# A change to a kernel

A Trainium2 kernel in raw Bass. Each change is traced through the code before it is run; then its result is given, and at the end why.

## The inputs

From the reference program:

~~~python
D_MODEL = 1024
BATCH = 1
SEQ = 1024
DEPTH = 2
GRID_W = 64
CTX_LEN = 256
EPS = 1e-6
NEG_INF = -1e30
HEAD_DIM = 64
N_Q_HEADS = (D_MODEL // 2) // HEAD_DIM
N_KV_HEADS = N_Q_HEADS // 4
Q_GROUP = N_Q_HEADS // N_KV_HEADS
WINDOW = 128
BLOCK = 128
ROPE_BASE = 10000.0
ATT_WIDTH = N_Q_HEADS * HEAD_DIM
KV_WIDTH = N_KV_HEADS * HEAD_DIM
GM_WIDTH = D_MODEL // 2
GM_GROUPS = 8
GM_GROUP_DIM = GM_WIDTH // GM_GROUPS
CHUNK = 128
Q_END = ATT_WIDTH
KV_END = Q_END + 2 * KV_WIDTH
IN_WIDTH = KV_END + 2 * GM_WIDTH
MIX_WIDTH = ATT_WIDTH + GM_WIDTH
POOL_SIZES = (2, 4, 8, 16)
POOL_GROUPS = len(POOL_SIZES)
POOL_GROUP_DIM = D_MODEL // POOL_GROUPS
D_FF_DENSE = 256 * ((8 * D_MODEL // 3 + 255) // 256)
N_EXPERTS = 8
TOP_K = 2
D_FF_EXPERT = 7 * D_MODEL // 2
N_EVEN = (DEPTH + 1) // 2
N_ODD = DEPTH // 2
kernel_name = "hybrid_window_gmlp_pool_moe_dit"
_drawn_inputs = setup_inputs
def setup_inputs(seed: int = 0) -> dict:
    key = jax.random.key(seed)
    ks = jax.random.split(key, 24)
    D = D_MODEL
    f32 = jnp.float32
    nrm = lambda k, shp, s: jax.random.normal(k, shp, f32) * s
    return {
        "x": nrm(ks[0], (BATCH, SEQ, D), 1.0),
        "c": nrm(ks[1], (BATCH, D), 1.0),
        "ctx": nrm(ks[2], (BATCH, CTX_LEN, D), 1.0),
        "c_ctx": nrm(ks[3], (D,), 1.0),
        "w_ada": nrm(ks[4], (DEPTH, D, 6 * D), D ** -0.5),
        "b_ada": nrm(ks[5], (DEPTH, 6 * D), 0.02),
        "w_in": nrm(ks[6], (N_EVEN, D, IN_WIDTH), D ** -0.5),
        "attn_sink": nrm(ks[7], (N_EVEN, N_Q_HEADS), 1.0),
        "gm_gain": 1.0 + nrm(ks[8], (N_EVEN, GM_WIDTH), 0.1),
        "gm_w_s": nrm(ks[9], (N_EVEN, GM_GROUPS, CHUNK, CHUNK), CHUNK ** -0.5),
        "gm_b_s": 1.0 + nrm(ks[10], (N_EVEN, GM_GROUPS, CHUNK), 0.1),
        "w_out": nrm(ks[11], (N_EVEN, MIX_WIDTH, D), MIX_WIDTH ** -0.5),
        "ffn_w_gate": nrm(ks[12], (N_EVEN, D, D_FF_DENSE), D ** -0.5),
        "ffn_w_up": nrm(ks[13], (N_EVEN, D, D_FF_DENSE), D ** -0.5),
        "ffn_w_down": nrm(ks[14], (N_EVEN, D_FF_DENSE, D), D_FF_DENSE ** -0.5),
        "pool_w": nrm(ks[15], (N_ODD, POOL_GROUPS, POOL_GROUP_DIM, POOL_GROUP_DIM), POOL_GROUP_DIM ** -0.5),
        "pool_scale": 1.0 + nrm(ks[16], (N_ODD, D), 0.1),
        "router_w": nrm(ks[17], (N_ODD, D, N_EXPERTS), D ** -0.5),
        "moe_w_gate": nrm(ks[18], (N_ODD, N_EXPERTS, D, D_FF_EXPERT), D ** -0.5),
        "moe_w_up": nrm(ks[19], (N_ODD, N_EXPERTS, D, D_FF_EXPERT), D ** -0.5),
        "moe_w_down": nrm(ks[20], (N_ODD, N_EXPERTS, D_FF_EXPERT, D), D_FF_EXPERT ** -0.5),
        "final_gain": 1.0 + nrm(ks[21], (D,), 0.1),
    }
def setup_inputs(seed=0):
    import zlib
    import numpy as np
    out = dict(_drawn_inputs(seed))
    spreads = {}
    factors = {'attn_sink': 31.127}
    for name, (base, spread) in spreads.items():
        noise = np.random.default_rng([zlib.crc32(name.encode()), seed]).standard_normal(out[name].shape)
        drawn = base * np.exp(spread * noise) if base else spread * noise
        out[name] = __import__('jax').numpy.asarray(drawn.astype(out[name].dtype))
    for name, factor in factors.items():
        out[name] = (out[name] * factor).astype(out[name].dtype)
    return out
~~~

## The kernel

This version passes the check below. Parts that the changes do not touch are left out, as marked.

~~~python
from contextlib import ExitStack
import numpy as np
import concourse.bass as bass
from concourse import mybir
P = 128
D = 1024
SEQ = 1024
CTX_LEN = 256
DEPTH = 2
GRID_W = 64
EPS = 1e-6
NEG_INF = -1e30
# ... lines 13 to 24 left out
TOP_K = 2
REST_VECTORS = [(0, v) for v in range(2, 6)] + [(1, v) for v in range(6)]
KD = D // P
TX = SEQ // P
# ... lines 29 to 31 left out
TOKENS = 512
TILES_PASS = TOKENS // P
ROUND = 16
WIDTHS = (128, 144, 160) + tuple(range(256, TOKENS + 1, ROUND))
MAX_PASSES = N_EXPERTS + (TOP_K * SEQ - N_EXPERTS) // TOKENS
MAX_PASSES_PAD = 16
SLOT_TILES = MAX_PASSES * TILES_PASS
LISTED_TILES = SLOT_TILES + TILES_PASS
def constants():
    f = np.float32
    out = {"ident": np.eye(P, dtype=f), "ones": np.ones((P, P), f)}
    axis = HEAD // 2
# ... lines 44 to 61 left out
    out["count_up"] = np.arange(MAX_PASSES_PAD, dtype=f)
    out["lanes"] = np.arange(P, dtype=f)
# ... lines 64 to 69 stand in the diff
    used = []
# ... lines 71 to 73 left out
    def sem(name):
        used.append(nc.alloc_semaphore(f"{phase}_{name}"))
        return used[-1]
    ctx.callback(clear)
    return sem
def modulation_phase(nc, mod, dram, keep):
    F, R = mybir.dt.float32, mybir.dt.float32r
    ACT, ALU = mybir.ActivationFunctionType, mybir.AluOpType
    ctx = ExitStack()
    with ctx:
        def sb(n, s, d=F):
            return ctx.enter_context(nc.sbuf_tensor(f"mod_{n}", s, d))
        def ps(n, s):
            bank = ctx.enter_context(nc.psum_tensor(f"mod_{n}_ps", [P, 512], F))
# ... lines 88 to 90 left out
        sem = phase_semaphores(nc, ctx, "mod")
# ... lines 92 to 100 left out
        sums = sb("sums", [P, TX + TC])
        mean = sb("mean", [P, TX + TC])
        root = sb("root", [P, TX + TC])
        rstd = sb("rstd", [P, TX + TC])
# ... lines 105 to 108 left out
        small_ld, x_ld = sem("small_ld"), [sem(f"x_ld{i}") for i in range(3)]
# ... lines 110 to 112 left out
        squared, rooted, dchain, normed = sem("squared"), sem("rooted"), sem("dchain"), sem("normed")
        turned, whole, rounded, split = sem("turned"), sem("whole"), sem("rounded"), sem("split")
        CHUNKS = 2 * D // 512
        GROUPS = [(0, 4, 0), (4, 4, 0), (TX, TC, 2)]
        block = ctx.enter_context(nc.Block())
# ... lines 118 to 130 left out
        def _(pool):
            x_tiles = mod["x"].rearrange("a (t p) d -> p (a t) d", p=P)
            pool.dma_start(x_sb[:, 0:4, :], x_tiles[:, 0:4, :]).then_inc(x_ld[0], 16)
            pool.dma_start(x_sb[:, 4:TX, :], x_tiles[:, 4:TX, :]).then_inc(x_ld[1], 16)
            pool.dma_start(x_sb[:, TX:TX + TC, :], mod["ctx"].rearrange("a (t p) d -> p (a t) d", p=P)).then_inc(x_ld[2], 16)
# ... lines 136 to 241 left out
    F, R = mybir.dt.float32, mybir.dt.float32r
# ... lines 243 to 245 left out
        def sb(n, s, d=F):
            return ctx.enter_context(nc.sbuf_tensor(f"proj_{n}", s, d))
# ... lines 248 to 252 left out
        sem = phase_semaphores(nc, ctx, "proj")
# ... lines 254 to 268 left out
        rounded, split, mm, turned, turned_out, ready, chain, squared = (
            sem(n) for n in ("rounded", "split", "mm", "turned", "turned_out", "ready", "chain", "squared"))
# ... lines 271 to 277 left out
        block = ctx.enter_context(nc.Block())
# ... lines 279 to 360 left out
            def link(ins):
                chain_n[0] += 1
                ins.then_inc(chain, 1)
                dve.wait_ge(chain, chain_n[0])
# ... lines 365 to 418 left out
        def _(pool):
            pool.wait_ge(turned_out, len(turns))
def attention_phase(nc, sink, w_ada, dram, keep):
    F, R = mybir.dt.float32, mybir.dt.float32r
    ACT, ALU, AX = mybir.ActivationFunctionType, mybir.AluOpType, mybir.AxisListType
    ctx = ExitStack()
    with ctx:
        def sb(n, s, d=F):
            return ctx.enter_context(nc.sbuf_tensor(f"att_{n}", s, d))
        def ps(n, s):
            return ctx.enter_context(nc.psum_tensor(f"att_{n}_ps", s, F))
        sem = phase_semaphores(nc, ctx, "att")
# ... lines 431 to 433 left out
        mask_r = sb("mask_r", [P, 3 * P], R)
# ... lines 435 to 442 stand in the diff
        sink_exp, sums, total, inverse = ([sb(f"{n}{i}", [P, 1]) for i in range(3)] for n in ("sink_exp", "sums", "total", "inverse"))
# ... lines 444 to 450 left out
        ld, made, scored, chain, minus_ok, exp_ok = (sem(n) for n in ("ld", "made", "scored", "chain", "minus", "exp"))
        turned, copied, valued, scaled, inverse_ok, written = (
            sem(n) for n in ("turned", "copied", "valued", "scaled", "inverse_ok", "written"))
# ... lines 454 to 457 left out
        block = ctx.enter_context(nc.Block())
        @block.sync
        def _(sp):
            sp.dma_start(prob[0][:, 0:3 * P], dram["mask"]).then_inc(ld, 16)
            sp.dma_start(sinks[:, :], sink[0, :].partition_broadcast(P)).then_inc(ld, 16)
            def load_mod(j):
                layer, vec = REST_VECTORS[j // 2]
                if j >= 2:
                    sp.wait_ge(summed, (j - 1) * KD // 2)
# ... lines 467 to 484 stand in the diff
# ... lines 485 to 537 left out
            def link(ins):
                chain_n[0] += 1
                ins.then_inc(chain, 1)
                dve.wait_ge(chain, chain_n[0])
# ... lines 542 to 623 left out
    F = mybir.dt.float32
# ... lines 625 to 627 left out
        def sb(n, s):
            return ctx.enter_context(nc.sbuf_tensor(f"rest_{n}", s, F))
        sem = phase_semaphores(nc, ctx, "rest")
        rows = [i for i, (layer, vec) in enumerate(REST_VECTORS) if vec < 3 or (layer, vec) == (1, 5)]
        columns = [i for i, (layer, vec) in enumerate(REST_VECTORS) if vec >= 3]
# ... lines 633 to 638 left out
        ld, row_mm, row_out, col_mm, biased, stored = (
            sem(n) for n in ("ld", "row_mm", "row_out", "col_mm", "biased", "stored"))
# ... lines 641 to 644 left out
        block = ctx.enter_context(nc.Block())
# ... lines 646 to 678 left out
        def _(act):
            for b in range(BLOCKS):
                act.wait_ge(raw_ld[b % 2], 16 * (b // 2 + 1))
                act.activation(keep["w_out_hi"][:, b * KB:(b + 1) * KB, :], raw[b % 2][:, :, :], ACT.Copy).then_inc(rounded, 1)
# ... lines 683 to 703 left out
    F, R = mybir.dt.float32, mybir.dt.float32r
# ... lines 705 to 707 left out
        def sb(n, s, d=F):
            return ctx.enter_context(nc.sbuf_tensor(f"mix_{n}", s, d))
# ... lines 710 to 714 left out
        sem = phase_semaphores(nc, ctx, "mix")
# ... lines 716 to 718 left out
        bias = sb("bias", [P, GM_GROUPS])
        gain = sb("gain", [P, GM])
        mean, root, rstd = sb("mean", [P, TX]), sb("root", [P, TX]), sb("rstd", [P, TX])
# ... lines 722 to 733 left out
        y_ps = [ps(f"y{i}", [P, 512]) for i in range(4)]
        ld, x_ld = sem("ld"), [sem(f"x_ld{i}") for i in range(2)]
        w_turned, w_copied, chain, rooted, v_ok, mixed, gm_ok = (
            sem(n) for n in ("w_turned", "w_copied", "chain", "rooted", "v_ok", "mixed", "gm_ok"))
        turned, cat_rounded, cat_split, y_mm, y_read, x_ok, squared, s_mean, s_root, s_rstd, x_normed = (
            sem(n) for n in ("turned", "cat_rounded", "cat_split", "y_mm", "y_read", "x_ok", "squared", "s_mean", "s_root",
                             "s_rstd", "x_normed"))
        x_st = [sem(f"x_st{i}") for i in range(2)]
        mean_ok = sem("mean_ok")
# ... lines 743 to 745 left out
        block = ctx.enter_context(nc.Block())
        x_tiles = gm["x"].rearrange("a (t p) d -> (a t) p d", p=P)
        @block.sync
        def _(sp):
            sp.dma_start(w_s[:, :, :], gm["w_s"].rearrange("a g t s -> t (a g) s")).then_inc(ld, 16)
            sp.dma_start(bias[:, :], gm["b_s"].rearrange("a g t -> t (a g)")).then_inc(ld, 16)
            sp.dma_start(gain[:, :], gm["gain"][0, :].partition_broadcast(P)).then_inc(ld, 16)
            for t in range(TX):
                if t >= 2:
                    sp.wait_ge(x_ok, t - 1)
                sp.dma_start(x_in[t % 2][:, :], x_tiles[t]).then_inc(x_ld[t % 2], 16)
        @block.gpsimd
        def _(pool):
            for t in range(TX):
                pool.wait_ge(x_normed, t + 1)
                pool.dma_start(dram["x2"][t * P:(t + 1) * P, :], x_new[t % 2][:, :]).then_inc(x_st[t % 2], 16)
                pool.dma_start(dram["xn"][t * P:(t + 1) * P, :], x_norm[t % 2][:, :]).then_inc(x_st[t % 2], 16)
            for i in range(2):
                pool.wait_ge(x_st[i], 32 * (TX // 2))
# ... lines 765 to 837 left out
            def link(ins):
                chain_n[0] += 1
                ins.then_inc(chain, 1)
                dve.wait_ge(chain, chain_n[0])
# ... lines 842 to 874 left out
            def norm(t):
                dve.wait_ge(squared, t + 1)
                dve.tensor_scalar(smean[:, t:t + 1], ssum[:, t:t + 1], 1.0 / D, EPS, ALU.mult, ALU.add).then_inc(s_mean, 1)
                dve.wait_ge(s_root, t + 1)
                dve.reciprocal(srstd[:, t:t + 1], sroot[:, t:t + 1]).then_inc(s_rstd, 1)
# ... lines 880 to 890 left out
    F = mybir.dt.float32
# ... lines 892 to 894 left out
        def sb(n, s, d=F):
            return ctx.enter_context(nc.sbuf_tensor(f"pool_{n}", s, d))
# ... lines 897 to 901 left out
        sem = phase_semaphores(nc, ctx, "pool")
        G = len(POOL_SIZES)
        GD = D // G
        band, edge, weights, x_norm = (keep[n] for n in ("pool_band", "pool_edge", "pool_weights", "xn_rows"))
        shift, scale, gate, scales = (sb(n, [P, D]) for n in ("shift", "scale", "gate", "scales"))
# ... lines 907 to 913 left out
        sums, root, rstd = (sb(n, [P, 2 * TX]) for n in ("sums", "root", "rstd"))
        eps = sb("eps", [P, 1])
        diff_ps = [ps(f"diff{i}", [P, 512]) for i in range(2)]
        turn_ps = [ps(f"turn{i}", [P, 4, P]) for i in range(2)]
        y_ps = [ps(f"y{i}", [P, 512]) for i in range(4)]
        turned, turned_out = sem("turned"), sem("turned_out")
        mod_ld, out_ld, x_st = (sem(n) for n in ("mod_ld", "out_ld", "x_st"))
        x_ld = [sem(f"x_ld{t}") for t in range(TX)]
        squared, rooted, ready = ([sem(f"{n}{i}") for i in range(2)] for n in ("squared", "rooted", "ready"))
        chain, eps_ok, scaled_ok, h_ok, diffed, copied, y_mm, y_read, x_ok, normed = (
            sem(n) for n in ("chain", "eps_ok", "scaled_ok", "h_ok", "diffed", "copied", "y_mm", "y_read", "x_ok", "normed"))
        block = ctx.enter_context(nc.Block())
        @block.sync
        def _(sp):
            for t in range(TX):
                sp.dma_start(x[:, t, :], dram["x2"][t * P:(t + 1) * P, :]).then_inc(x_ld[t], 16)
                if t == 0:
                    for i, to in enumerate((shift, scale)):
                        sp.dma_start(to[:, :], dram["pool_mod"][i, :].partition_broadcast(P)).then_inc(mod_ld, 16)
            sp.dma_start(gate[:, :], dram["pool_mod"][2, :].partition_broadcast(P)).then_inc(out_ld, 16)
            sp.dma_start(scales[:, :], pool_scale[0, :].partition_broadcast(P)).then_inc(out_ld, 16)
        @block.gpsimd
        def _(pool):
            for t in range(TX):
                pool.wait_ge(normed, t + 1)
                pool.dma_start(dram["x3"][t * P:(t + 1) * P, :], x[:, t, :]).then_inc(x_st, 16)
                pool.dma_start(dram["xn"][t * P:(t + 1) * P, :], x_norm[:, t, :]).then_inc(x_st, 16)
            pool.wait_ge(x_st, 32 * TX)
# ... lines 942 to 1011 left out
            def norm(t):
                act.wait_ge(x_ok, t + 1)
                sum_squares(1, t)
                act.wait_ge(ready[1], t + 1)
                act.activation(x_norm[:, t, :], x[:, t, :], ACT.Copy, scale=rstd[:, TX + t:TX + t + 1]).then_inc(normed, 1)
# ... lines 1017 to 1033 left out
            def link(ins):
                chain_n[0] += 1
                ins.then_inc(chain, 1)
                dve.wait_ge(chain, chain_n[0])
            def norm(which, t):
                i = which * TX + t
                dve.wait_ge(rooted[which], t + 1)
                dve.reciprocal(rstd[:, i:i + 1], root[:, i:i + 1]).then_inc(ready[which], 1)
                dve.wait_ge(ready[which], t + 1)
# ... lines 1043 to 1071 left out
def routing_phase(nc, router_w, dram, keep):
    F, I = mybir.dt.float32, mybir.dt.int32
    ACT, ALU, AX = mybir.ActivationFunctionType, mybir.AluOpType, mybir.AxisListType
    ctx = ExitStack()
    with ctx:
        def sb(n, s, d=F):
            return ctx.enter_context(nc.sbuf_tensor(f"route_{n}", s, d))
        def ps(n, s):
            bank = ctx.enter_context(nc.psum_tensor(f"route_{n}_ps", [P, 512], F))
# ... lines 1081 to 1083 left out
        sem = phase_semaphores(nc, ctx, "route")
        E = N_EXPERTS
        router = sb("router", [P, KD, E])
        before = sb("before", [P, P])
# ... lines 1088 to 1107 left out
        slot_f = sb("slot_f", [P, TOP_K, TX])
# ... lines 1109 to 1111 left out
        M = MAX_PASSES_PAD
        started, ended, here, part, counts = (sb(n, [P, M, E]) for n in ("started", "ended", "here", "part", "counts"))
# ... lines 1114 to 1122 stand in the diff
        turn_ps = [ps(f"turn{i}", [P, TOKENS]) for i in range(3)]
        logit_t_ps = [ps(f"logit_t{g}", [P, TOKENS]) for g in range(2)]
        logit_ps = ps("logit", [P, TX, E])
# ... lines 1126 to 1134 stand in the diff
        def _(sp):
            sp.dma_start(router[:, :, :], router_w.rearrange("a (k p) e -> p (a k) e", p=P)).then_inc(router_ld, 16)
            for to, name in ((before[:, :], "before"), (ones[:, :], "ones"), (keep["tokens"][:, :], "tokens")):
                sp.dma_start(to, dram[name]).then_inc(ld, 16)
            sp.dma_start(expert_of[:, :], dram["count_up"][0:E].partition_broadcast(P)).then_inc(ld, 16)
# ... lines 1140 to 1145 stand in the diff
        def _(pe):
# ... lines 1147 to 1166 left out
            for t in range(TX):
# ... lines 1168 to 1182 stand in the diff
            for i in range(2 * KD):
                k = i % KD
                act.wait_ge(turned, i + 1)
                act.activation(h[i][:, :], turn_ps[i % 3][:, :], ACT.Identity, scale=keep["moe_cols"][:, 0, k:k + 1],
                               bias=keep["moe_cols"][:, 1, k:k + 1]).then_inc(h_ok, 1)
            act.wait_ge(gap_ok, 1)
            act.activation(gap_exp[:, :], gap[:, :], ACT.Exp).then_inc(exp_ok, 1)
        @block.vector
        def _(dve):
            chain_n = [0]
            def link(ins):
                chain_n[0] += 1
                ins.then_inc(chain, 1)
                dve.wait_ge(chain, chain_n[0])
            def over_tiles(ap):
                return ap.unsqueeze(1).to_broadcast([P, TX, E])
            for g in range(2):
# ... lines 1200 to 1206 stand in the diff
                m = dve.max(best[:, t, :], logits[:, t, :])
# ... lines 1208 to 1221 left out
            dve.tensor_tensor(keep["weight"][:, 1, :], gap_exp[:, :], keep["weight"][:, 0, :], ALU.mult)
# ... lines 1223 to 1246 left out
            link(dve.scalar_tensor_tensor(slots[:, :, :], over_tiles(starts[:, :]), float(TOKENS), ranks[:, :, :],
                                          ALU.mult, ALU.add))
# ... lines 1249 to 1265 stand in the diff
            def by_expert(ap):
                return ap.unsqueeze(1).to_broadcast([P, M, E])
# ... lines 1268 to 1278 left out
            link(dve.tensor_tensor(above[:, :, :], count[:, :].unsqueeze(2).to_broadcast([P, M, len(WIDTHS)]),
                                   width_of[:, :].unsqueeze(1).to_broadcast([P, M, len(WIDTHS)]), ALU.is_gt))
            link(dve.reduce_sum(table_f[:, 1, :], above[:, :, :], AX.X))
# ... lines 1282 to 1288 stand in the diff
    ctx = ExitStack()
    with ctx:
        def sb(n, s, d=F):
            return ctx.enter_context(nc.sbuf_tensor(f"out_{n}", s, d))
# ... lines 1293 to 1306 stand in the diff
        def _(sp):
            sp.dma_start(gain[:, :], final_gain.partition_broadcast(P)).then_inc(ld, 16)
            for t in range(TX):
                sp.dma_start(x[:, t, :], dram["x3"][t * P:(t + 1) * P, :]).then_inc(x_ld[t], 16)
            rows = out.rearrange("a (t p) d -> (a t) p d", p=P)
            for t in range(TX):
                sp.wait_ge(done, t + 1)
# ... lines 1314 to 1347 stand in the diff
                if t >= 2:
# ... lines 1349 to 1361 stand in the diff
    gate_w, up_w, down_w = weights
    ctx = ExitStack()
    with ctx:
        def sb(n, s, d=F):
            return ctx.enter_context(nc.sbuf_tensor(f"{name}_{n}", s, d))
        def ps(n):
            return ctx.enter_context(nc.psum_tensor(f"{name}_{n}", [P, TOKENS], F))
# ... lines 1369 to 1371 left out
        sem = phase_semaphores(nc, ctx, name)
# ... lines 1373 to 1385 left out
        y_out = sb("y_out", [P, 2, D])
        g_ps = [ps(f"g{f}") for f in range(FB)]
        u_ps = [ps(f"u{f}") for f in range(FB)]
        y_ps = [ps(f"y{i}") for i in range(4)]
        x_ps = [g_ps[0], u_ps[0], g_ps[1], u_ps[1]]
        g_loaded, u_loaded, d_loaded = ([sem(f"{n}_ld{i}") for i in range(2)] for n in "gud")
        x_loaded, all_stored = (sem(n) for n in ("x_ld", "all_st"))
        aside_ld = sem("aside_ld") if aside else None
        y_stored = [sem(f"y_st{i}") for i in range(2)]
# ... lines 1395 to 1399 left out
        y_done, y_added, y_turned, y_left, y_right = (sem(n) for n in ("y_mm", "y_add", "y_t2", "y_l", "y_r"))
        gate_loaded = sem("gate_ld") if table is not None else None
        gate_all = y_t[:, 0:2, :].rearrange("p a b -> p (a b)")
        def few(width):
            return table is not None and width == P
        S0 = 0 if table is None else 16
# ... lines 1406 to 1411 stand in the diff
            if table is None:
# ... lines 1413 to 1507 left out
        def _(pool):
            pool.sem_inc(x_turned, X0)
            def fetch(p):
                pool.wait_ge(x_turned, p * KD + X0)
                for t in range(TILES_PASS):
                    rows_of(pool, p, t, x_rows[:, t, :]).then_inc(x_loaded, 16)
            def add_result(p):
                for t in range(TILES_PASS):
# ... lines 1516 to 1527 stand in the diff
            each_pass(pool, one_pass)
            if aside:
                pool.wait_ge(aside_ld, 16 * len(aside))
# ... lines 1531 to 1672 left out
        @block.scalar
# ... lines 1674 to 1682 stand in the diff
                act.activation(hi[par][:, :, :], raw[par][:, :, :], ACT.Copy).then_inc(rounded, 1)
# ... lines 1684 to 1726 left out
            def pass_of_few(p):
# ... lines 1728 to 1739 left out
                    step(c, parity(p, c), c < C - 1)
# ... lines 1741 to 1750 stand in the diff
                    return
                if table is not None:
                    act.sem_inc(gate_loaded, 16)
# ... lines 1754 to 1768 left out
                for t in range(TILES_PASS):
# ... lines 1770 to 1785 stand in the diff
            round_u(0, 0, 0)
# ... lines 1787 to 1790 left out
            for i in range(2):
                act.wait_ge(y_stored[i], ran * (TILES_PASS // 2) * 16 + S0)
            act.sem_inc(all_stored, 1)
# ... lines 1794 to 1799 stand in the diff
                dve.sem_inc(y_added, A0)
            dve.sem_inc(g_split, W0)
            dve.sem_inc(u_split, W0)
            dve.sem_inc(d_split, W0)
# ... lines 1804 to 1866 left out
            def pass_of_few(p):
# ... lines 1868 to 1881 left out
                dve.wait_ge(gate_loaded, (p + 1) * 16)
# ... lines 1883 to 1889 stand in the diff
            def one_pass(p, width, narrow):
# ... lines 1891 to 1893 left out
                cols = 2 * width if narrow else width
# ... lines 1895 to 1939 left out
                else:
                    dve.wait_ge(y_added, (p + 1) * C * KD + A0)
                    dve.sem_inc(y_whole, 1)
                tiles = -(-width // P)
# ... lines 1944 to 1950 stand in the diff
                rest_u(0, 0, 0)
# ... lines 1952 to 1956 left out
            each_width(dve, "dve", one_pass)
# ... lines 1958 to 1965 stand in the diff
        outer.enter_context(nc.allow_non_contiguous_dma(reason="small vectors and tables, one number to a partition"))
        def sb(stack, n, s, d=F):
            return stack.enter_context(nc.sbuf_tensor(n, s, d))
        keep = {
            "ident": sb(outer, "ident", [P, P]),
# ... lines 1971 to 1984 stand in the diff
            keep["c_silu"] = left.enter_context(nc.sbuf_tensor("c_silu", [P, 2, KD], F))
            with right:
# ... lines 1987 to 1996 left out
                keep["gate0"] = left.enter_context(nc.sbuf_tensor("gate0", [P, D], F))
                keep["att"] = left.enter_context(nc.sbuf_tensor("att", [P, Q_HEADS // 2, SEQ], F))
                with nc.sbuf_tensor("mod_sum", [P, len(REST_VECTORS), D], F) as keep["mod_sum"]:
# ... lines 2000 to 2005 left out
        def tile_rows(y):
            return lambda p, t: y[bass.ds((p * TILES_PASS + t) * P, P), :]
# ... lines 2008 to 2011 left out
        with pooling:
            for name, shape in (("pool_band", [P, groups, 3, P]), ("pool_edge", [P, groups, 2, P]),
                                ("pool_weights", [P, groups, wide // P, wide])):
                keep[name] = sb(pooling, name, shape)
# ... lines 2016 to 2022 stand in the diff
            pool_phase(nc, a["pool_scale"], keep["ident"], dram, keep)
            routing_phase(nc, a["router_w"], dram, keep)
        def slot_tile(pool, p, t, to):
            pool.tensor_copy(keep["token_now"][:, t:t + 1], keep["token_of"][:, bass.ds(p * TILES_PASS + t, 1)]).then_inc(picked, 1)
# ... lines 2027 to 2035 stand in the diff
# ... lines 2036 to 2043 left out
        return nc.dram_tensor(name, a.shape, mybir.dt.from_np(a.dtype), kind="ExternalInput").ap()
    for name in _INS:
        aps[name] = declare(f"in_{name}", np.ascontiguousarray(inputs[name]))
    for name, table in constants().items():
# ... lines 2048 to 2052 left out
~~~

## The check

Each version is built for the chip and then run in the instruction-level simulator with its race detector on. The run must end, and the outputs must be finite and agree with the reference within bounds. A version can fail by a data race, a semaphore race, a deadlock, NaN or inf, wrong values, a read of memory that it has not written, or a refusal by the build. The simulator fills memory that was never written with NaN and refuses most reads of bytes that still belong to an earlier tile. The race detector takes semaphore waits and drains, with what follows from them, as order. Queue order serves between TensorE's matmuls and transposes, except in the row-tile case below; on another engine it does not order a compute instruction's write after an earlier compute instruction's read, whatever the distance. It also counts as data races, when nothing orders them, two engines on one PSUM bank and 32-partition quadrant, reads included; two matmuls from different row tiles of one tiling mode into one bank and quadrant; and two Pool instructions in which different Q7 cores both read or both write the same 16 partitions, the cores being counted from each operand's start partition. A wait on an engine's compute instruction covers its earlier compute instructions. Most reads of SBUF or PSUM bytes last written under another tensor's name are refused, padding included.

## Change 1, to the kernel above

~~~diff
--- before.py
+++ after.py
@@ -64,6 +64,7 @@
     out["tile_starts"] = np.arange(LISTED_TILES + 1, dtype=f) * f(P)
     out["width_starts"] = np.array((0,) + WIDTHS[:-1], f)
     out["half_starts"] = (np.arange(TOKENS // ROUND) * 2 * ROUND).astype(f)
+    out["spare_starts"] = (SEQ + np.arange(LISTED_TILES) % TILES_PASS * P).astype(f)
     out["tokens"] = (np.arange(TX)[None, :] * P + np.arange(P)[:, None]).astype(np.int32)
     return {name: np.ascontiguousarray(a) for name, a in out.items()}
 def phase_semaphores(nc, ctx, phase):
@@ -435,8 +436,6 @@
         ident_r = sb("ident_r", [P, P], R)
         w_mod = [sb(f"w_mod{i}", [P, KD // 2, D]) for i in range(2)]
         w_mod_ld, summed = [sem(f"w_mod_ld{i}") for i in range(2)], sem("summed")
-        zeros = sb("zeros", [P, D // 2])
-        zeroed, cleared = sem("zeroed"), sem("cleared")
         sinks = sb("sinks", [P, Q_HEADS])
         top = sb("top", [P, Q_HEADS])
         minus = [sb(f"minus{i}", [P, Q_HEADS]) for i in range(2)]
@@ -467,18 +466,8 @@
                 rows = slice(j % 2 * D // 2, (j % 2 + 1) * D // 2)
                 sp.dma_start(w_mod[j % 2][:, :, :], w_ada[layer, rows, vec * D:(vec + 1) * D].rearrange("(k p) f -> p k f", p=P))\
                   .then_inc(w_mod_ld[j % 2], 16)
-            sp.wait_ge(zeroed, 1)
-            rows = dram["y"].rearrange("(a p c) (s d) -> a p (c s) d", p=P, c=TILES_PASS, s=2)
-            for i in range(max(len(REST_VECTORS), MAX_PASSES)):
-                if i < len(REST_VECTORS):
-                    load_mod(2 * i)
-                    load_mod(2 * i + 1)
-                if i < MAX_PASSES:
-                    sp.dma_start(rows[i], zeros[:, :].unsqueeze(1).to_broadcast([P, 2 * TILES_PASS, D // 2])).then_inc(cleared, 16)
-            sp.wait_ge(cleared, 16 * MAX_PASSES)
-        @block.gpsimd
-        def _(pool):
-            pool.memset(zeros[:, :], 0.0).then_inc(zeroed, 1)
+            for j in range(2 * len(REST_VECTORS)):
+                load_mod(j)
         @block.tensor
         def _(pe):
             def score(s):
@@ -1114,9 +1103,12 @@
         count, above, table_f = sb("count", [P, M]), sb("above", [P, M, len(WIDTHS)]), sb("table_f", [P, 2, M])
         width_of = sb("width_of", [P, len(WIDTHS)])
         half_of, halves = sb("half_of", [P, TOKENS // ROUND]), sb("halves", [P, E, TOKENS // ROUND])
+        spare_starts = sb("spare_starts", [P, LISTED_TILES])
         lanes, tile_starts = sb("lanes", [P, P]), sb("tile_starts", [P, LISTED_TILES + 1])
         from_tile = sb("from_tile", [P, TOP_K * TX, LISTED_TILES + 1])
-        in_tile = sb("in_tile", [P, TOP_K * TX, LISTED_TILES])
+        hot = sb("hot", [P, TOP_K * TX, LISTED_TILES])
+        in_tile = sb("in_tile", [P, TOP_K * TX, 2, LISTED_TILES])
+        above_lane = sb("above_lane", [P, TOP_K * TX])
         on_lane = sb("on_lane", [P, TOP_K * TX, P])
         tile_no, lane_no = sb("tile_no", [P, TOP_K * TX]), sb("lane_no", [P, TOP_K * TX])
         token_f = sb("token_f", [P, TX])
@@ -1126,9 +1118,9 @@
         rank_ps = ps("rank", [P, TX * E])
         total_ps = ps("total", [P, TX * E])
         list_ps = turn_ps[0]
-        ld, turned, h_ok, logit_mm, chain, exp_ok, either_ok, ranked, slots_ok, placed, listed = (
+        ld, turned, h_ok, logit_mm, chain, exp_ok, either_ok, ranked, placed, listed = (
             sem(n) for n in ("ld", "turned", "h_ok", "logit_mm", "chain", "exp_ok", "either_ok", "ranked",
-                             "slots_ok", "placed", "listed"))
+                             "placed", "listed"))
         gap_ok, logit_t_mm, logit_t_out, router_ld = (sem(n) for n in ("gap_ok", "logit_t_mm", "logit_t_out", "router_ld"))
         block = ctx.enter_context(nc.Block())
         @block.sync
@@ -1140,6 +1132,7 @@
             sp.dma_start(pass_of[:, :], dram["count_up"][0:M].partition_broadcast(P)).then_inc(ld, 16)
             sp.dma_start(width_of[:, :], dram["width_starts"].partition_broadcast(P)).then_inc(ld, 16)
             sp.dma_start(half_of[:, :], dram["half_starts"].partition_broadcast(P)).then_inc(ld, 16)
+            sp.dma_start(spare_starts[:, :], dram["spare_starts"].partition_broadcast(P)).then_inc(ld, 16)
             sp.dma_start(lanes[:, :], dram["lanes"].partition_broadcast(P)).then_inc(ld, 16)
             sp.dma_start(tile_starts[:, :], dram["tile_starts"].partition_broadcast(P)).then_inc(ld, 16)
         @block.tensor
@@ -1168,15 +1161,15 @@
                 pe.wait_ge(logit_t_out, t // 4 + 1)
                 m = pe.transpose(logit_ps[:, t, :], logits_t[:, t * P:(t + 1) * P], keep["ident"][0:E, 0:E])
             m.then_inc(logit_mm, 1)
-            pe.wait_ge(ld, 16 * 9)
+            pe.wait_ge(ld, 16 * 10)
             pe.wait_ge(either_ok, 1)
             flat = either[:, :, :].rearrange("p t e -> p (t e)")
             pe.matmul(rank_ps[:, :], before[:, :], flat, start=True, stop=True)
             pe.matmul(total_ps[:, :], ones[:, :], flat, start=True, stop=True).then_inc(ranked, 1)
             pe.wait_ge(placed, 1)
             for m in range(TOP_K * TX):
-                last = pe.matmul(list_ps[:, 0:LISTED_TILES], on_lane[:, m, :], in_tile[:, m, :], start=(m == 0),
-                                 stop=(m == TOP_K * TX - 1))
+                last = pe.matmul(list_ps[:, 0:2 * LISTED_TILES], on_lane[:, m, :],
+                                 in_tile[:, m, :, :].rearrange("p a l -> p (a l)"), start=(m == 0), stop=(m == TOP_K * TX - 1))
             last.then_inc(listed, 1)
         @block.scalar
         def _(act):
@@ -1200,7 +1193,7 @@
                 dve.wait_ge(logit_t_mm, g + 1)
                 dve.tensor_copy(logits_t[:, g * TOKENS:(g + 1) * TOKENS], logit_t_ps[g][0:E, :]).then_inc(logit_t_out, 1)
             dve.wait_ge(logit_mm, 1)
-            dve.wait_ge(ld, 16 * 9)
+            dve.wait_ge(ld, 16 * 10)
             dve.tensor_copy(token_f[:, :], keep["tokens"][:, :])
             link(dve.tensor_copy(logits[:, :, :], logit_ps[:, :, :]))
             for t in range(TX):
@@ -1249,17 +1242,21 @@
             for i in range(TOP_K):
                 link(dve.tensor_tensor(picked[:, :, :], slots[:, :, :], chosen[i][:, :, :], ALU.mult))
                 link(dve.reduce_sum(slot_f[:, i, :], picked[:, :, :], AX.X))
-            dve.tensor_copy(keep["slot"][:, :, :], slot_f[:, :, :]).then_inc(slots_ok, 1)
             M2, L = TOP_K * TX, LISTED_TILES
             slot_row = slot_f[:, :, :].rearrange("p i t -> p (i t)")
             link(dve.tensor_tensor(from_tile[:, :, :], slot_row.unsqueeze(2).to_broadcast([P, M2, L + 1]),
                                    tile_starts[:, :].unsqueeze(1).to_broadcast([P, M2, L + 1]), ALU.is_ge))
-            dve.tensor_tensor(in_tile[:, :, :], from_tile[:, :, 0:L], from_tile[:, :, 1:L + 1], ALU.subtract)
+            dve.tensor_tensor(hot[:, :, :], from_tile[:, :, 0:L], from_tile[:, :, 1:L + 1], ALU.subtract)
             link(dve.reduce_sum(tile_no[:, :], from_tile[:, :, 1:L + 1], AX.X))
             link(dve.scalar_tensor_tensor(lane_no[:, :], tile_no[:, :], float(-P), slot_row, ALU.mult, ALU.add))
-            for i in range(TOP_K):
-                dve.tensor_tensor(in_tile[:, i * TX:(i + 1) * TX, :], in_tile[:, i * TX:(i + 1) * TX, :],
-                                  token_f[:, :].unsqueeze(2).to_broadcast([P, TX, L]), ALU.mult)
+            dve.tensor_tensor(in_tile[:, :, 1, :], hot[:, :, :],
+                              keep["weight"][:, :, :].rearrange("p i t -> p (i t)").unsqueeze(2).to_broadcast([P, M2, L]), ALU.mult)
+            link(dve.tensor_tensor(above_lane[:, :].rearrange("p (i t) -> p i t", i=TOP_K),
+                                   token_f[:, :].unsqueeze(1).to_broadcast([P, TOP_K, TX]),
+                                   lane_no[:, :].rearrange("p (i t) -> p i t", i=TOP_K), ALU.subtract))
+            link(dve.tensor_tensor(in_tile[:, :, 0, :], above_lane[:, :].unsqueeze(2).to_broadcast([P, M2, L]),
+                                   spare_starts[:, :].unsqueeze(1).to_broadcast([P, M2, L]), ALU.subtract))
+            dve.tensor_tensor(in_tile[:, :, 0, :], in_tile[:, :, 0, :], hot[:, :, :], ALU.mult)
             dve.tensor_tensor(on_lane[:, :, :], lane_no[:, :].unsqueeze(2).to_broadcast([P, M2, P]),
                               lanes[:, :].unsqueeze(1).to_broadcast([P, M2, P]), ALU.is_equal).then_inc(placed, 1)
             by_pass = pass_of[:, :].unsqueeze(2).to_broadcast([P, M, E])
@@ -1282,7 +1279,9 @@
             link(dve.tensor_copy(table_f[:, 0, M - 1:M], ends[:, E - 1:E]))
             dve.tensor_copy(keep["table"][:, :, :], table_f[0:1, :, :])
             dve.wait_ge(listed, 1)
-            dve.tensor_copy(keep["token_of"][:, :], list_ps[:, 0:LISTED_TILES])
+            dve.scalar_tensor_tensor(keep["token_of"][:, :], list_ps[:, 0:LISTED_TILES], token_f[:, 0:1], spare_starts[:, :],
+                                     ALU.add, ALU.add)
+            dve.tensor_copy(keep["weight_of"][:, :], list_ps[:, LISTED_TILES:2 * LISTED_TILES])
 def output_phase(nc, final_gain, dram, keep, out):
     F = mybir.dt.float32
     ACT, ALU = mybir.ActivationFunctionType, mybir.AluOpType
@@ -1293,14 +1292,12 @@
         sem = phase_semaphores(nc, ctx, "out")
         gain = sb("gain", [P, D])
         x = sb("x", [P, TX, D])
-        y = sb("y", [P, TX, TOP_K, D])
         square = sb("square", [P, D])
         result = [sb(f"result{i}", [P, D]) for i in range(2)]
-        sums, mean, root, rstd = (sb(n, [P, TX]) for n in ("sums", "mean", "root", "rstd"))
-        ld, x_ok, squared, mean_ok, rooted, ready, done, chain = (
-            sem(n) for n in ("ld", "x_ok", "squared", "mean_ok", "rooted", "ready", "done", "chain"))
+        sums, root, rstd = (sb(n, [P, TX]) for n in ("sums", "root", "rstd"))
+        eps = sb("eps", [P, 1])
+        ld, eps_ok, squared, rooted, ready, done = (sem(n) for n in ("ld", "eps_ok", "squared", "rooted", "ready", "done"))
         x_ld = [sem(f"x_ld{t}") for t in range(TX)]
-        y_ld = [sem(f"y_ld{t}") for t in range(TX)]
         stored = [sem(f"stored{i}") for i in range(2)]
         block = ctx.enter_context(nc.Block())
         @block.sync
@@ -1314,34 +1311,21 @@
                 sp.dma_start(rows[t], result[t % 2][:, :]).then_inc(stored[t % 2], 16)
             for i in range(2):
                 sp.wait_ge(stored[i], 16 * (TX // 2))
-        @block.gpsimd
-        def _(pool):
-            for t in range(TX):
-                for i in range(TOP_K):
-                    pool.indirect_dma_start(y[:, t, i, :], None, dram["y"],
-                                            bass.IndirectOffsetOnAxis(ap=keep["slot"][:, i, t:t + 1], axis=0)).then_inc(y_ld[t], 16)
         @block.scalar
         def _(act):
+            act.wait_ge(eps_ok, 1)
             for t in range(TX):
-                act.wait_ge(x_ok, t + 1)
+                act.wait_ge(x_ld[t], 16)
                 if t:
                     act.wait_ge(squared, t)
                 act.activation(square[:, :], x[:, t, :], ACT.Square, accum_out=sums[:, t:t + 1]).then_inc(squared, 1)
-                act.wait_ge(mean_ok, t + 1)
-                act.activation(root[:, t:t + 1], mean[:, t:t + 1], ACT.Sqrt).then_inc(rooted, 1)
+                act.wait_ge(squared, t + 1)
+                act.activation(root[:, t:t + 1], sums[:, t:t + 1], ACT.Sqrt, scale=1.0 / D, bias=eps[:, 0:1]).then_inc(rooted, 1)
         @block.vector
         def _(dve):
-            def add(t):
-                dve.wait_ge(x_ld[t], 16)
-                dve.wait_ge(y_ld[t], 16 * TOP_K)
-                for i in range(TOP_K):
-                    dve.scalar_tensor_tensor(x[:, t, :], y[:, t, i, :], keep["weight"][:, i, t:t + 1], x[:, t, :],
-                                             ALU.mult, ALU.add).then_inc(chain if i == 0 else x_ok, 1)
-                    if i == 0:
-                        dve.wait_ge(chain, t + 1)
-            def norm(t):
-                dve.wait_ge(squared, t + 1)
-                dve.tensor_scalar(mean[:, t:t + 1], sums[:, t:t + 1], 1.0 / D, EPS, ALU.mult, ALU.add).then_inc(mean_ok, 1)
+            dve.memset(eps[:, :], EPS).then_inc(eps_ok, 1)
+            dve.wait_ge(ld, 16)
+            for t in range(TX):
                 dve.wait_ge(rooted, t + 1)
                 dve.reciprocal(rstd[:, t:t + 1], root[:, t:t + 1]).then_inc(ready, 1)
                 dve.wait_ge(ready, t + 1)
@@ -1349,13 +1333,7 @@
                     dve.wait_ge(stored[t % 2], 16 * (t // 2))
                 dve.scalar_tensor_tensor(result[t % 2][:, :], x[:, t, :], rstd[:, t:t + 1], gain[:, :], ALU.mult, ALU.mult)\
                    .then_inc(done, 1)
-            add(0)
-            dve.wait_ge(ld, 16)
-            for t in range(TX):
-                if t + 1 < TX:
-                    add(t + 1)
-                norm(t)
-def expert_mlp_phase(nc, name, shape, weights, columns, ident, rows_of, y_rows, table, aside=None, gate_row=None):
+def expert_mlp_phase(nc, name, shape, weights, columns, ident, rows_of, y_rows, table, aside=None, gate_row=None, results=None):
     F, R = mybir.dt.float32, mybir.dt.float32r
     ACT, ALU, AX = mybir.ActivationFunctionType, mybir.AluOpType, mybir.AxisListType
     passes, C = shape
@@ -1406,6 +1384,10 @@
         def wait_stored(eng, p, t):
             if table is not None or 2 * p + t // 2:
                 eng.wait_ge(y_stored[t % 2], (p * (TILES_PASS // 2) + t // 2) * 16 + S0)
+        weighed = sem("weighed") if table is not None else None
+        scattered = sem("scattered") if table is not None else None
+        def weight_at(t):
+            return 1.0 if table is None else results.weight_now[:, t:t + 1]
         W0, U0, X0, H0, Y0, A0, T0, O0 = 1, 2 * FB, KD, FB, 2 * KD, 4, KD, TILES_PASS
         block = ctx.enter_context(nc.Block())
         def each_pass(eng, body):
@@ -1516,12 +1498,33 @@
                     pool.wait_ge(y_left, p * TILES_PASS + t + 1 + O0)
                     pool.wait_ge(y_right, p * TILES_PASS + t + 1 + O0)
                     pool.dma_start(y_rows(p, t), y_out[:, t % 2, :], accum_op=ALU.add).then_inc(y_stored[t % 2], 16)
+            def scatter_result(p):
+                for t in range(TILES_PASS):
+                    for i in range(2):
+                        pool.wait_ge(y_stored[i], (p * (TILES_PASS // 2) + (t + 1 - i) // 2 + 1) * 16)
+                    pool.wait_ge(y_left, p * TILES_PASS + t + 1 + O0)
+                    pool.wait_ge(y_right, p * TILES_PASS + t + 1 + O0)
+                    pool.sem_inc(scattered, 1)
+                    results.add(pool, t, y_out[:, t % 2, :]).then_inc(y_stored[t % 2], 16)
             def one_pass(p):
+                if table is not None:
+                    for i in range(2):
+                        pool.wait_ge(y_stored[i], (p * (TILES_PASS // 2) + 1) * 16)
+                    results.name_rows(pool, p).then_inc(weighed, 1)
+                    pool.wait_ge(weighed, p + 1)
                 if has_next(p):
                     fetch(p + 1)
                 if table is None:
                     add_result(p)
-            fetch(0)
+                else:
+                    scatter_result(p)
+            if table is not None:
+                fetch(0)
+                for i, rows in enumerate(results.spare_rows):
+                    pool.wait_ge(y_added, A0)
+                    pool.dma_start(rows.rearrange("(c p) d -> p c d", p=P), y_out[:, :, :]).then_inc(y_stored[i], 16)
+            else:
+                fetch(0)
             if aside:
                 for to, rows in aside:
                     pool.dma_start(to, rows).then_inc(aside_ld, 16)
@@ -1674,9 +1677,6 @@
         def _(act):
             act.sem_inc(silu_done, H0)
             act.sem_inc(y_left, O0)
-            if table is not None:
-                for i in range(2):
-                    act.sem_inc(y_stored[i], 16)
             def round_up(n, par, raw, hi, loaded, rounded, freed, count):
                 act.wait_ge(freed, count)
                 act.wait_ge(loaded[par], (n - par) * 8 + 16)
@@ -1741,10 +1741,6 @@
                 ready_tokens(p + 1)
                 act.wait_ge(y_right, (p + 1) * TILES_PASS + O0)
                 act.sem_inc(y_left, TILES_PASS)
-                act.dma_start(y_rows(p, 0), y_out[:, 0, :]).then_inc(y_stored[0], 16)
-                for t in range(1, TILES_PASS):
-                    act.wait_ge(y_stored[t % 2], (p * (TILES_PASS // 2) + t // 2 + 1) * 16)
-                    act.sem_inc(y_stored[t % 2], 16)
             def one_pass(p, width, narrow):
                 if few(width):
                     pass_of_few(p)
@@ -1770,16 +1766,10 @@
                     if t < tiles:
                         act.wait_ge(y_turned, p * KD + 2 * t + 1 + T0)
                         wait_stored(act, p, t)
-                        act.activation(y_out[:, t % 2, 0:D // 2], y_ps[2 * t % 4][:, :], ACT.Copy)\
+                        if table is not None:
+                            act.wait_ge(weighed, p + 1)
+                        act.activation(y_out[:, t % 2, 0:D // 2], y_ps[2 * t % 4][:, :], ACT.Copy, scale=weight_at(t))\
                            .then_inc(y_left, TILES_PASS - tiles + 1 if t == tiles - 1 else 1)
-                        if table is None:
-                            continue
-                        act.wait_ge(y_left, p * TILES_PASS + t + 1 + O0)
-                        act.wait_ge(y_right, p * TILES_PASS + t + 1 + O0)
-                        act.dma_start(y_rows(p, t), y_out[:, t % 2, :]).then_inc(y_stored[t % 2], 16)
-                    else:
-                        act.wait_ge(y_stored[t % 2], (p * (TILES_PASS // 2) + t // 2 + 1) * 16)
-                        act.sem_inc(y_stored[t % 2], 16)
             if table is None:
                 ready_tokens(0)
             round_g(0, 0, 0)
@@ -1794,6 +1784,7 @@
         @block.vector
         def _(dve):
             if table is not None:
+                dve.memset(y_out[:, :, :], 0.0)
                 dve.memset(y_t[:, :, :], 0.0).then_inc(y_added, A0)
                 dve.wait_ge(y_added, A0)
             else:
@@ -1883,7 +1874,9 @@
                 dve.wait_ge(y_stored[0], (p * (TILES_PASS // 2) + 1) * 16)
                 for half in range(2):
                     cols = slice(half * 512, (half + 1) * 512)
-                    last = dve.tensor_tensor(y_out[:, 0, cols], y_ps[half][:, :], gate_all[:, cols], ALU.mult)
+                    dve.wait_ge(weighed, p + 1)
+                    last = dve.scalar_tensor_tensor(y_out[:, 0, cols], y_ps[half][:, :], weight_at(0), gate_all[:, cols],
+                                                    ALU.mult, ALU.mult)
                 last.then_inc(y_right, TILES_PASS)
                 dve.sem_inc(y_added, C * KD)
                 dve.sem_inc(y_whole, 1)
@@ -1944,7 +1937,9 @@
                 for t in range(tiles):
                     dve.wait_ge(y_turned, p * KD + 2 * t + 2 + T0)
                     wait_stored(dve, p, t)
-                    dve.tensor_copy(y_out[:, t % 2, D // 2:D], y_ps[(2 * t + 1) % 4][:, :])\
+                    if table is not None:
+                        dve.wait_ge(weighed, p + 1)
+                    dve.tensor_scalar(y_out[:, t % 2, D // 2:D], y_ps[(2 * t + 1) % 4][:, :], weight_at(t), None, ALU.mult)\
                        .then_inc(y_right, TILES_PASS - tiles + 1 if t == tiles - 1 else 1)
             if table is not None:
                 rest_g(0, 0, 0)
@@ -1958,8 +1953,8 @@
 def backbone(nc, a, tables, out):
     F, R, I = mybir.dt.float32, mybir.dt.float32r, mybir.dt.int32
     dram = dict(tables)
-    for name, shape, dtype in (("pool_mod", [4, D], F), ("x2", [SEQ, D], F), ("x3", [SEQ, D], F), ("xn", [SEQ, D], F),
-                               ("y", [SLOT_TILES * P, D], F)):
+    for name, shape, dtype in (("pool_mod", [4, D], F), ("x2", [SEQ, D], F), ("x3", [SEQ + TOKENS, D], F),
+                               ("xn", [SEQ + TOKENS, D], F)):
         dram[name] = nc.dram_tensor(f"scratch_{name}", shape, dtype).ap()
     outer = ExitStack()
     with outer:
@@ -1971,14 +1966,17 @@
             "ffn_cols": sb(outer, "ffn_cols", [P, 3, KD]),
             "moe_cols": sb(outer, "moe_cols", [P, 3, KD]),
             "weight": sb(outer, "weight", [P, TOP_K, TX]),
-            "slot": sb(outer, "slot", [P, TOP_K, TX], I),
             "token_of": sb(outer, "token_of", [P, LISTED_TILES], I),
+            "weight_of": sb(outer, "weight_of", [P, LISTED_TILES]),
+            "row_now": sb(outer, "row_now", [P, TILES_PASS], I),
+            "weight_now": sb(outer, "weight_now", [P, TILES_PASS]),
             "token_now": sb(outer, "token_now", [P, TILES_PASS], I),
             "tokens": sb(outer, "tokens", [P, TX], I),
             "table": sb(outer, "table", [1, 2, MAX_PASSES_PAD], I),
         }
         picked = outer.enter_context(nc.semaphore("picked"))
         gathered = outer.enter_context(nc.semaphore("gathered"))
+        named = outer.enter_context(nc.semaphore("named"))
         right, right_short, left, tokens_side = ExitStack(), ExitStack(), ExitStack(), ExitStack()
         with left:
             keep["attn_cols"] = left.enter_context(nc.sbuf_tensor("attn_cols", [P, 4, KD], F))
@@ -2016,7 +2014,9 @@
             tables_aside = (
                 (keep["pool_band"][:, :, :, :], dram["band"].rearrange("g e s t -> s g e t")),
                 (keep["pool_edge"][:, :, :, :], dram["edge"].rearrange("g e s t -> s g e t")),
-                (keep["pool_weights"][:, :, :, :], a["pool_w"].rearrange("a g (c p) d -> p (a g) c d", p=P)))
+                (keep["pool_weights"][:, :, :, :], a["pool_w"].rearrange("a g (c p) d -> p (a g) c d", p=P)),
+                *((dram["xn"][SEQ + i * P:SEQ + (i + 1) * P, :].rearrange("p (k q) -> p k q", q=P),
+                   keep["ident"][:, :].unsqueeze(1).to_broadcast([P, KD, P])) for i in range(TILES_PASS)))
             expert_mlp_phase(nc, "ffn", (SEQ // TOKENS, FF_DENSE // CHUNK_FF), (a["ffn_w_gate"], a["ffn_w_up"], a["ffn_w_down"]),
                              keep["ffn_cols"], keep["ident"], token_tile, tile_rows(dram["x2"]), None, tables_aside)
             keep["xn_rows"] = sb(pooling, "xn_rows", [P, TX, D])
@@ -2027,9 +2027,22 @@
             pool.wait_ge(picked, p * TILES_PASS + t + 1)
             pool.sem_inc(gathered, 1)
             return pool.indirect_dma_start(to, None, dram["xn"], bass.IndirectOffsetOnAxis(ap=keep["token_now"][:, t:t + 1], axis=0))
+        class results:
+            weight_now = keep["weight_now"]
+            spare_rows = [dram["x3"][SEQ + i * TOKENS // 2:SEQ + (i + 1) * TOKENS // 2, :] for i in range(2)]
+            @staticmethod
+            def name_rows(pool, p):
+                here = bass.ds(p * TILES_PASS, TILES_PASS)
+                pool.tensor_copy(keep["row_now"][:, :], keep["token_of"][:, here]).then_inc(named, 1)
+                pool.wait_ge(named, p + 1)
+                return pool.tensor_copy(keep["weight_now"][:, :], keep["weight_of"][:, here])
+            @staticmethod
+            def add(pool, t, rows):
+                return pool.indirect_dma_start(dram["x3"], bass.IndirectOffsetOnAxis(ap=keep["row_now"][:, t:t + 1], axis=0),
+                                               rows, None, compute_op=mybir.AluOpType.add)
         experts = tuple(w.rearrange("a e r c -> (a e) r c") for w in (a["moe_w_gate"], a["moe_w_up"], a["moe_w_down"]))
         expert_mlp_phase(nc, "moe", (MAX_PASSES, FF_EXPERT // CHUNK_FF), experts, keep["moe_cols"], keep["ident"], slot_tile,
-                         tile_rows(dram["y"]), keep["table"], None, dram["pool_mod"][3, :])
+                         None, keep["table"], None, dram["pool_mod"][3, :], results)
         output_phase(nc, a["final_gain"], dram, keep, out)
 _INS = ["x", "c", "ctx", "c_ctx", "w_ada", "b_ada", "w_in", "attn_sink", "gm_gain", "gm_w_s", "gm_b_s", "w_out",
         "ffn_w_gate", "ffn_w_up", "ffn_w_down", "pool_w", "pool_scale", "router_w",
~~~

### Trace

1. Hunks in order.
 - `constants()` gains `spare_starts`, 48 floats.
 - Attention loses `zeros`, `zeroed`, `cleared`, the clearing of `dram["y"]` and its Pool body; `load_mod(j)` runs over 20 j.
 - Routing gains `spare_starts`, `hot` and `above_lane`, a fourth axis on `in_tile`, a tenth load on `ld`, and a list matmul twice as wide; it loses `slots_ok` and `keep["slot"]`.
 - Output loses its gather of `y`, its combine and `mean`; it gains `eps`.
 - The expert phase gains `weighed`, `scattered`, `weight_at` and `scatter_result`, spare-row stores and a `y_out` memset; ACT loses its stores and its `y_stored` increments.
 - `backbone` lengthens `x3` and `xn` to 1536 rows, adds `weight_of`, `row_now`, `weight_now`, `named`, four asides and class `results`.

2. Attention. `sp.wait_ge(zeroed, 1)` goes together with the memset that met it, and `cleared` goes with its stores. `load_mod` keeps its order j = 0..19. At j = 2 it waits `summed` >= 4, at j = 19 >= 72, as before. The only printed users of `dram["y"]` were the clearing, the ACT stores and the output gather, and all three are gone.

3. Routing loads. Counted on `ld`: before, ones, tokens, expert_of, pass_of, width_of, half_of, spare_starts, lanes, tile_starts, which is ten. Both PE and DVE wait for `16 * 10`, so the full count covers the new table.

4. Do the listed rows come out right? MAX_PASSES = 8 + 2040 // 512 = 11, SLOT_TILES = 44, LISTED_TILES = 48. For a slot in tile l and lane q with token n, `hot` is 1 at l. `above_lane` is n - q, and `in_tile[:, :, 0, :]` becomes n - q - spare[l]. The matmul selects lane q. Then `token_f[:, 0:1]` (equal to the lane, since tokens[p, 0] = p) and `spare_starts` are added, giving n. An empty slot gives spare[l] + q, from 1024 to 1024 + 384 + 127 = 1535, inside 1536 rows. Every value is a small integer, at most one term is nonzero, and the int32 result is exact. The second half gives the weight, or 0 when empty.

5. DVE order in routing. `hot` is written before the linked `reduce_sum`, and a wait on an engine's compute instruction covers its earlier compute instructions. `lane_no`, `above_lane` and the subtract into `in_tile[:, :, 0, :]` are each linked before their reader. The last multiply and the weight product precede `on_lane`, whose `placed` PE awaits. `keep["weight"]` row 1 is written long before, with many links between. The matmul moves 96 columns, within one bank. The closing `scalar_tensor_tensor` has one PSUM input, one SBUF input and a [P, 1] pointer scalar, which the Trainium skill's PSUM page permits (at most one tensor input from PSUM); `listed` orders it.

6. Are spare rows of `xn` written before a gather reads them? Four asides store `ident`, repeated 8 times, to rows 1024..1535. The destination names each element once; only the source repeats. Pool ends the ffn phase on `16 * len(aside)` = 112. The later pool phase rewrites only rows 0..1023. Gathered padding is therefore finite.

7. Spare rows of `x3`. DVE clears `y_out`, then clears `y_t` with `y_added` += 4; Pool waits `A0` = 4 before both stores. Each of the two stores reads all of `y_out[:, :, :]`, yet each increments only its own `y_stored[i]`. Suspicion: ACT's `wait_stored` at p = 0, t = 0 asks only `y_stored[0]` >= 16, so it might overwrite slot 0 while store 1 still reads it. ACT also waits `weighed` >= 1, and Pool issues that copy only after `y_stored[i]` >= 16 for both i. DVE waits `weighed` too, in the wide pass and in `pass_of_few`. That line holds the order.

8. Scatter counts, p = 0, from 16 on each semaphore.
 - t = 0 asks (16, 16).
 - t = 1 asks (32, 16).
 - t = 2 asks (32, 32).
 - t = 3 asks (48, 32).
 - p = 1 opens with (48, 48).

 Each scatter therefore starts only after the previous one has fully landed, which answers the DMA page's warning about accumulates beside other accesses of the same bytes. For p = 10, t = 3 the counts are (20 + 2 + 1) * 16 = 368 and 352. The final ACT wait, `ran * 2 * 16 + 16`, is 368 at eleven passes, the exact total. No two increments of one semaphore are in flight together.

9. Are indices repeated in one scatter? The same page says a duplicate loses an addend. A tile belongs to one expert, which takes a token once; empty lanes have distinct spare rows per lane. The 128 rows are unique.

10. Reuse of `row_now` and `weight_now`. `name_rows(p + 1)` runs after both `y_stored` reach the end of pass p. Those scatters waited for all four `y_left` and `y_right` of pass p, so the readers of `weight_now` and the DMA's offsets are finished. `row_now` is waited through `named`, `weight_now` through `weighed`. All Pool operands start at partition 0, so Q7 cores keep their own partitions.

11. Short passes. With one tile, `y_left` or `y_right` rises by 4 at that tile, and t = 1..3 scatter whatever `y_out` holds. Those lists name spare rows only, and the memset makes the data finite. In `pass_of_few` ACT raises `y_left` by 4 after `y_right` is complete, and `y_right` needs `weighed`, so an earlier activation's increment has already landed. Pool reads slot t % 2, which the next pass rewrites only after `y_stored`.

12. Deadlock? Pool's order is name(p), fetch(p + 1), scatter(p). fetch(p + 1) waits `x_turned` >= (p + 2) * KD, which concerns tokens of pass p, fetched one pass earlier. name(p) waits for scatters already issued. `ready_tokens(p + 1)` on ACT needs fetch(p + 1), which precedes scatter(p). No cycle shows in the printed lines. `scattered` has no waiter.

13. New operands. ACT `Copy` with a [P, 1] scale is already the form of `x_norm` in the pool phase. The DVE product in `pass_of_few` reads one PSUM and one SBUF tensor. For ffn the factor is 1.0 and the data unchanged. `results` is used only where `table` is set, and its comprehension reaches `dram` through the enclosing function.

14. Output. ACT waits `x_ld[t]`, squares, waits `squared` >= t + 1, then takes the root of sums / D + eps, with `eps_ok` waited once. DVE reads `x[:, t, :]` after `rooted`, which follows `x_ld[t]`. `result` reuse at t = 2 asks `stored[0]` >= 16, and at t = 7 asks `stored[1]` >= 48. The weighted sum already sits in `x3`.

15. Space. Outer tables grow by under a KiB, and routing by roughly 6 KiB in a phase whose total cannot be formed here.

16. Weighing: no fault survived. The riskiest new access is the overlap of the spare stores' read of `y_out` with the first results, closed by `act.wait_ge(weighed, p + 1)` behind Pool's waits on both `y_stored`. Next comes the read-modify-write of `x3`, closed by the two-semaphore wait in `scatter_result`. What remains open is unseen code and the total of space. The forecast is a pass.

Verdict before the run: it passes the check (chance of passing: 87 in 100).

### Result

The version passed the check. It also gave the right result on a Trainium2 chip.

## Why change 1 passed

A near version read memory that it had not written, or went out of bounds:

~~~text
RuntimeError: Attempt to read data for sbuf tensor moe_y_out (id: 241) accessed memory that's potentially conflicting with
  - ffn_y_t (line 1338, 
~~~

From that version to this one (the hunks that bear on the fault; 12 others are left out):

~~~diff
--- before.py
+++ after.py
@@ -1512,10 +1520,10 @@
                     scatter_result(p)
             if table is not None:
+                fetch(0)
                 for i, rows in enumerate(results.spare_rows):
-                    pool.dma_start(rows.rearrange("p (k q) -> p k q", q=P), ident[:, :].unsqueeze(1).to_broadcast([P, KD, P]))\
-                        .then_inc(y_stored[i], 16)
-                for i in range(2):
-                    pool.wait_ge(y_stored[i], 16)
-            fetch(0)
+                    pool.wait_ge(y_added, A0)
+                    pool.dma_start(rows.rearrange("(c p) d -> p c d", p=P), y_out[:, :, :]).then_inc(y_stored[i], 16)
+            else:
+                fetch(0)
             if aside:
                 for to, rows in aside:
@@ -1777,4 +1785,5 @@
         def _(dve):
             if table is not None:
+                dve.memset(y_out[:, :, :], 0.0)
                 dve.memset(y_t[:, :, :], 0.0).then_inc(y_added, A0)
                 dve.wait_ge(y_added, A0)
~~~

The easiest place to break is the scatter after a short pass. `scatter_result` issues four scatters whatever the width, reading `y_out[:, t % 2, :]`, while a pass with one tile writes only `y_out[:, 0, :]`. If the first pass is that short, t = 1 reads slot 1 before any result is written there.

`dve.memset(y_out[:, :, :], 0.0)` keeps this right: it writes both slots under `moe_y_out` first. It precedes the `y_t` memset that raises `y_added` by 4, and `pool.wait_ge(y_added, A0)` holds Pool's first read until then. Results come later still, behind `weighed`.

The near version has no such memset and fills its spare rows from `ident`. Its message refuses a read of `moe_y_out` whose bytes still belong to `ffn_y_t`, the earlier phase's tensor at that place. The message does not name the reading instruction; it is likely the t = 1 scatter of a one-tile pass. The rule comes from the check and the message: most reads of bytes last written under another tensor's name are refused, even if the data would land only on spare rows. The near version on a chip: not run.

The trace in hindsight. The forecast was right. Step 11 decided it: it found that a short pass scatters "whatever `y_out` holds" and closed it with the memset, the line the near version lacks. Its reason there was finiteness; the message shows that ownership of the bytes is also at stake. Step 16 ranked the spare stores' overlap first, which the near run does not bear on. Recounted and true: `16 * 10`, rows up to 1535, 112 on `aside_ld`, 368 and 352 in step 8, waits 4 and 72. Step 12's account of `x_turned` and `ready_tokens` rested on left-out lines, and step 15 formed no total; the pass settles both for the simulator, and the chip result was right.

To carry over. When a store or scatter is issued a fixed number of times while short passes write only part of its staging buffer, check that every slot is written under that buffer's own name, and ordered, before the first read.
